# Phase 7 epilogue: reassigning the final norm's gain multiply between Pool and Vector, with a fused last tile

A Trainium2 kernel in raw Bass, reviewed for correctness before it was run.

## The reference

~~~python
import math
import jax, jax.numpy as jnp
from jax import lax
import numpy as np
D_MODEL = 1024
BATCH = 1
SEQ = 256
DEPTH = 1
DEC_BATCH = 1
DEC_SEQ = 512
PAST_LEN = 128
GRID_W = 64
NA_WIDTH = D_MODEL // 2
NA_HEAD_DIM = 64
NA_HEADS = NA_WIDTH // NA_HEAD_DIM
NA_KH = 8
NA_KW = 16
NA_QB = 16
NA_KB = 32
RWKV_WIDTH = D_MODEL - NA_WIDTH
RWKV_HEAD_DIM = 64
RWKV_HEADS = RWKV_WIDTH // RWKV_HEAD_DIM
DECAY_LORA = 64
ICLR_LORA = 64
GATE_LORA = 128
RWKV_SPLITS = (RWKV_WIDTH, RWKV_WIDTH, RWKV_WIDTH, DECAY_LORA, DECAY_LORA, ICLR_LORA, ICLR_LORA, GATE_LORA)
RWKV_IN = sum(RWKV_SPLITS)
IN_WIDTH = 3 * NA_WIDTH + RWKV_IN
N_GROUPS = 4
EXPERTS_PER_GROUP = 8
N_EXPERTS = N_GROUPS * EXPERTS_PER_GROUP
EXPERT_HIDDEN = 512
TOP_K_IN_GROUP = 2
MOE_BLOCK = 256
NORM_EPS = 1e-6
LNX_EPS = 64e-5
MASK_VALUE = -1e30
kernel_name = 'hybrid_na_rwkv7_hmoe_encoder'
def rms_norm(x, g):
    xf = x.astype(jnp.float32)
    y = xf * lax.rsqrt(jnp.mean(xf * xf, axis=-1, keepdims=True) + NORM_EPS)
    return (y * g.astype(jnp.float32)).astype(x.dtype)
def _na_column_tables():
    nqb = GRID_W // NA_QB
    qcols = np.arange(GRID_W).reshape(nqb, NA_QB)
    band_start = np.clip(np.arange(nqb) * NA_QB - NA_KW // 2, 0, GRID_W - NA_KB)
    colidx = band_start[:, None] + np.arange(NA_KB)[None, :]
    win_start = np.clip(qcols - NA_KW // 2, 0, GRID_W - NA_KW)
    kc = colidx[:, None, :]
    valid = (kc >= win_start[..., None]) & (kc < win_start[..., None] + NA_KW)
    dxidx = np.clip(kc - qcols[..., None] + NA_KW - 1, 0, 2 * NA_KW - 2)
    return colidx.astype(np.int32), valid, dxidx.astype(np.int32)
def neighbourhood_attention(q, k, v, rpb):
    bsz, seq, _ = q.shape
    rows = seq // GRID_W
    kh = min(NA_KH, rows)
    nqb = GRID_W // NA_QB
    colidx, valid, dxidx = _na_column_tables()
    shp = (bsz, rows, GRID_W, NA_HEADS, NA_HEAD_DIM)
    q, k, v = q.reshape(shp), k.reshape(shp), v.reshape(shp)
    rpb_t = jnp.transpose(rpb[:, :, dxidx], (0, 2, 3, 1, 4)).astype(jnp.float32)
    col_mask = jnp.asarray(np.where(valid, 0.0, MASK_VALUE), jnp.float32)[:, :, None, :]
    colidx_j = jnp.asarray(colidx)
    scale = NA_HEAD_DIM ** -0.5
    def row_step(args):
        i, q_row = args
        rs = jnp.clip(i - kh // 2, 0, rows - kh)
        k_r = lax.dynamic_slice_in_dim(k, rs, kh, axis=1)[:, :, colidx_j]
        v_r = lax.dynamic_slice_in_dim(v, rs, kh, axis=1)[:, :, colidx_j]
        dy = rs + jnp.arange(kh) - i + (NA_KH - 1)
        bias = rpb_t[:, :, :, dy, :]
        qb = q_row.reshape(bsz, nqb, NA_QB, NA_HEADS, NA_HEAD_DIM)
        s = jnp.einsum('bnqhd,bmnkhd->bhnqmk', qb, k_r).astype(jnp.float32) * scale + bias + col_mask
        p = jax.nn.softmax(s.reshape(bsz, NA_HEADS, nqb, NA_QB, kh * NA_KB), axis=-1).reshape(s.shape)
        o = jnp.einsum('bhnqmk,bmnkhd->bnqhd', p.astype(v.dtype), v_r)
        return o.reshape(bsz, GRID_W, NA_WIDTH)
    out = lax.map(row_step, (jnp.arange(rows), jnp.moveaxis(q, 1, 0)))
    return jnp.moveaxis(out, 0, 1).reshape(bsz, seq, NA_WIDTH)
def token_shift(z, mu):
    prev = jnp.pad(z[:, :-1], ((0, 0), (1, 0), (0, 0)))
    nxt = jnp.pad(z[:, 1:], ((0, 0), (0, 1), (0, 0)))
    return z + mu[0] * (prev - z) + mu[1] * (nxt - z)
def wkv7_scan(r, w, k, v, a, b, reverse):
    bsz, seq, nh, n = r.shape
    def step(S, inp):
        r_t, w_t, k_t, v_t, a_t, b_t = inp
        sa = jnp.einsum('bhvk,bhk->bhv', S, a_t)
        S = S * w_t[:, :, None, :] + sa[..., None] * b_t[:, :, None, :] + v_t[..., None] * k_t[:, :, None, :]
        return S, jnp.einsum('bhvk,bhk->bhv', S, r_t)
    S0 = jnp.zeros((bsz, nh, n, n), jnp.float32)
    xs = tuple(jnp.moveaxis(t, 1, 0) for t in (r, w, k, v, a, b))
    _, ys = lax.scan(step, S0, xs, reverse=reverse)
    return jnp.moveaxis(ys, 0, 1)
def rwkv7_direction(rh, k, vh, kk, xw, xa, w0, w2, a0, a2, k_a, r_k, reverse):
    bsz, seq, _ = k.shape
    heads = lambda t: t.reshape(bsz, seq, RWKV_HEADS, RWKV_HEAD_DIM)
    logw = -jax.nn.softplus(-(w0 + jnp.tanh(xw) @ w2)) - 0.5
    decay = jnp.exp(-jnp.exp(logw))
    a = jax.nn.sigmoid(a0 + xa @ a2)
    kdh = heads(k * (1.0 + (a - 1.0) * k_a))
    wkv = wkv7_scan(rh, heads(decay), kdh, vh, -kk, kk * heads(a), reverse)
    bonus = jnp.sum(rh * kdh * r_k, axis=-1, keepdims=True) * vh
    return wkv, bonus
def rwkv7_bidirectional(z, mu, w0, w2, a0, a2, g2, k_k, k_a, r_k, lnx_g, lnx_b):
    bsz, seq, _ = z.shape
    heads = lambda t: t.reshape(bsz, seq, RWKV_HEADS, RWKV_HEAD_DIM)
    z = token_shift(z.astype(jnp.float32), mu.astype(jnp.float32))
    cuts = [int(c) for c in np.cumsum(RWKV_SPLITS)[:-1]]
    r, k, v, xw_f, xw_b, xa_f, xa_b, xg = jnp.split(z, cuts, axis=-1)
    g = jax.nn.sigmoid(xg) @ g2.astype(jnp.float32)
    kk = heads(k * k_k)
    kk = kk / jnp.maximum(jnp.sqrt(jnp.sum(kk * kk, axis=-1, keepdims=True)), 1e-12)
    rh, vh = heads(r), heads(v)
    wkv_f, bonus_f = rwkv7_direction(rh, k, vh, kk, xw_f, xa_f, w0[0], w2[0], a0[0], a2[0], k_a, r_k, False)
    wkv_b, bonus_b = rwkv7_direction(rh, k, vh, kk, xw_b, xa_b, w0[1], w2[1], a0[1], a2[1], k_a, r_k, True)
    wkv = wkv_f + wkv_b
    mean = jnp.mean(wkv, axis=-1, keepdims=True)
    var = jnp.mean(jnp.square(wkv - mean), axis=-1, keepdims=True)
    y = ((wkv - mean) * lax.rsqrt(var + LNX_EPS)).reshape(bsz, seq, RWKV_WIDTH) * lnx_g + lnx_b
    y = y + (bonus_f + bonus_b).reshape(bsz, seq, RWKV_WIDTH)
    return y * g
def hmoe(h, rg_w, rg_b, re_w, re_b, w1, w3, w2):
    bsz, seq, d = h.shape
    hf = h.reshape(-1, d)
    n_tok = hf.shape[0]
    pg = jax.nn.softmax((hf @ rg_w + rg_b).astype(jnp.float32), axis=-1)
    gsel = jnp.argmax(pg, axis=-1)
    gw = jnp.max(pg, axis=-1, keepdims=True)
    le = (hf @ re_w + re_b).astype(jnp.float32).reshape(n_tok, N_GROUPS, EXPERTS_PER_GROUP)
    le = jnp.take_along_axis(le, gsel[:, None, None], axis=1)[:, 0]
    top_p, top_i = lax.top_k(jax.nn.softmax(le, axis=-1), TOP_K_IN_GROUP)
    top_p = top_p / jnp.sum(top_p, axis=-1, keepdims=True)
    eid = (gsel[:, None] * EXPERTS_PER_GROUP + top_i).reshape(-1)
    wts = (gw * top_p).reshape(-1)
    tok = jnp.repeat(jnp.arange(n_tok, dtype=jnp.int32), TOP_K_IN_GROUP)
    n_slot = eid.shape[0]
    order = jnp.argsort(eid)
    se = eid[order]
    counts = jnp.bincount(eid, length=N_EXPERTS)
    start = jnp.cumsum(counts) - counts
    pcounts = (counts + MOE_BLOCK - 1) // MOE_BLOCK * MOE_BLOCK
    pend = jnp.cumsum(pcounts)
    pstart = pend - pcounts
    pos = pstart[se] + jnp.arange(n_slot) - start[se]
    n_blocks = -(-n_slot // MOE_BLOCK) + N_EXPERTS
    buf_tok = jnp.zeros((n_blocks * MOE_BLOCK,), jnp.int32).at[pos].set(tok[order])
    buf_w = jnp.zeros((n_blocks * MOE_BLOCK,), jnp.float32).at[pos].set(wts[order])
    block_exp = jnp.minimum(jnp.searchsorted(pend, jnp.arange(n_blocks) * MOE_BLOCK, side='right'), N_EXPERTS - 1)
    def block_step(args):
        t, e, wt = args
        xb = hf[t]
        hid = jax.nn.silu(xb @ w1[e]) * (xb @ w3[e])
        return (hid @ w2[e]) * wt[:, None].astype(hf.dtype)
    yb = lax.map(block_step, (buf_tok.reshape(n_blocks, MOE_BLOCK), block_exp, buf_w.reshape(n_blocks, MOE_BLOCK)))
    out = jnp.zeros_like(hf).at[buf_tok].add(yb.reshape(-1, d))
    return out.reshape(bsz, seq, d)
def encoder_layer(x, c, ada_w, ada_b, norm1_g, norm2_g, w_in, na_rpb, rwkv_mu, rwkv_w0, rwkv_w2,
                  rwkv_a0, rwkv_a2, rwkv_g2, rwkv_kk, rwkv_ka, rwkv_rk, rwkv_lnx_g, rwkv_lnx_b, w_out,
                  router_g_w, router_g_b, router_e_w, router_e_b, exp_w1, exp_w3, exp_w2):
    mod = (jax.nn.silu(c) @ ada_w + ada_b)[:, None, :]
    sh1, sc1, g1, sh2, sc2, g2 = jnp.split(mod, 6, axis=-1)
    h = rms_norm(x, norm1_g) * (1 + sc1) + sh1
    z = h @ w_in
    q_a, k_a, v_a, z_r = jnp.split(z, [NA_WIDTH, 2 * NA_WIDTH, 3 * NA_WIDTH], axis=-1)
    att = neighbourhood_attention(q_a, k_a, v_a, na_rpb)
    rec = rwkv7_bidirectional(z_r, rwkv_mu, rwkv_w0, rwkv_w2, rwkv_a0, rwkv_a2, rwkv_g2,
                              rwkv_kk, rwkv_ka, rwkv_rk, rwkv_lnx_g, rwkv_lnx_b).astype(x.dtype)
    x = x + g1 * (jnp.concatenate([att, rec], axis=-1) @ w_out)
    h = rms_norm(x, norm2_g) * (1 + sc2) + sh2
    x = x + g2 * hmoe(h, router_g_w, router_g_b, router_e_w, router_e_b, exp_w1, exp_w3, exp_w2)
    return x
def setup_inputs(seed: int = 0) -> dict:
    key = jax.random.key(seed)
    ks = jax.random.split(key, 32)
    nrm = lambda i, shape, s: jax.random.normal(ks[i], shape, jnp.float32) * s
    L, D = DEPTH, D_MODEL
    return {
        'x_prompt': nrm(0, (BATCH, SEQ, D), 1.0),
        'x_sample': nrm(1, (DEC_BATCH, DEC_SEQ, D), 1.0),
        'c_prompt': nrm(2, (BATCH, D), 1.0),
        'c_sample': nrm(3, (DEC_BATCH, D), 1.0),
        'ada_w': nrm(4, (L, D, 6 * D), 0.5 * D ** -0.5),
        'ada_b': nrm(5, (L, 6 * D), 0.02),
        'norm1_g': 1.0 + nrm(6, (L, D), 0.05),
        'norm2_g': 1.0 + nrm(7, (L, D), 0.05),
        'w_in': nrm(8, (L, D, IN_WIDTH), D ** -0.5),
        'na_rpb': nrm(9, (L, NA_HEADS, 2 * NA_KH - 1, 2 * NA_KW - 1), 0.1),
        'rwkv_mu': jax.random.uniform(ks[10], (L, 2, RWKV_IN), jnp.float32, 0.0, 0.5),
        'rwkv_w0': jax.random.uniform(ks[11], (L, 2, RWKV_WIDTH), jnp.float32, -6.5, -1.5),
        'rwkv_w2': nrm(12, (L, 2, DECAY_LORA, RWKV_WIDTH), 0.1 * DECAY_LORA ** -0.5),
        'rwkv_a0': nrm(13, (L, 2, RWKV_WIDTH), 0.1),
        'rwkv_a2': nrm(14, (L, 2, ICLR_LORA, RWKV_WIDTH), 0.1 * ICLR_LORA ** -0.5),
        'rwkv_g2': nrm(15, (L, GATE_LORA, RWKV_WIDTH), GATE_LORA ** -0.5),
        'rwkv_kk': 0.85 + nrm(16, (L, RWKV_WIDTH), 0.05),
        'rwkv_ka': 1.0 + nrm(17, (L, RWKV_WIDTH), 0.05),
        'rwkv_rk': nrm(18, (L, RWKV_HEADS, RWKV_HEAD_DIM), 0.1),
        'rwkv_lnx_g': 1.0 + nrm(19, (L, RWKV_WIDTH), 0.05),
        'rwkv_lnx_b': nrm(20, (L, RWKV_WIDTH), 0.02),
        'w_out': nrm(21, (L, D, D), D ** -0.5),
        'router_g_w': nrm(22, (L, D, N_GROUPS), D ** -0.5),
        'router_g_b': nrm(23, (L, N_GROUPS), 0.01),
        'router_e_w': nrm(24, (L, D, N_EXPERTS), D ** -0.5),
        'router_e_b': nrm(25, (L, N_EXPERTS), 0.01),
        'exp_w1': nrm(26, (L, N_EXPERTS, D, EXPERT_HIDDEN), D ** -0.5),
        'exp_w3': nrm(27, (L, N_EXPERTS, D, EXPERT_HIDDEN), D ** -0.5),
        'exp_w2': nrm(28, (L, N_EXPERTS, EXPERT_HIDDEN, D), EXPERT_HIDDEN ** -0.5),
        'final_g': 1.0 + nrm(29, (D,), 0.05),
    }
def reference(x_prompt, x_sample, c_prompt, c_sample, ada_w, ada_b, norm1_g, norm2_g, w_in, na_rpb,
              rwkv_mu, rwkv_w0, rwkv_w2, rwkv_a0, rwkv_a2, rwkv_g2, rwkv_kk, rwkv_ka, rwkv_rk,
              rwkv_lnx_g, rwkv_lnx_b, w_out, router_g_w, router_g_b, router_e_w, router_e_b,
              exp_w1, exp_w3, exp_w2, final_g):
    def trunk(x, c):
        for l in range(DEPTH):
            x = encoder_layer(x, c, ada_w[l], ada_b[l], norm1_g[l], norm2_g[l], w_in[l], na_rpb[l],
                              rwkv_mu[l], rwkv_w0[l], rwkv_w2[l], rwkv_a0[l], rwkv_a2[l], rwkv_g2[l],
                              rwkv_kk[l], rwkv_ka[l], rwkv_rk[l], rwkv_lnx_g[l], rwkv_lnx_b[l], w_out[l],
                              router_g_w[l], router_g_b[l], router_e_w[l], router_e_b[l],
                              exp_w1[l], exp_w3[l], exp_w2[l])
        return rms_norm(x, final_g)
    y_prompt = trunk(x_prompt, c_prompt)
    y_sample = trunk(x_sample, c_sample)
    return (y_prompt, y_sample)
_drawn_inputs = setup_inputs
def setup_inputs(seed=0):
    import zlib
    import numpy as np
    out = dict(_drawn_inputs(seed))
    spreads = {}
    factors = {'norm1_g': 3.697,
     'norm2_g': 2.914,
     'na_rpb': 8.0,
     'rwkv_w2': 8.0,
     'rwkv_a0': 7.772,
     'rwkv_a2': 7.573,
     'rwkv_kk': 3.478,
     'rwkv_ka': 3.449,
     'rwkv_lnx_g': 6.252,
     'rwkv_lnx_b': 24.076,
     'router_g_b': 8.0,
     'router_e_b': 6.728}
    for name, (base, spread) in spreads.items():
        noise = np.random.default_rng([zlib.crc32(name.encode()), seed]).standard_normal(out[name].shape)
        drawn = base * np.exp(spread * noise) if base else spread * noise
        out[name] = __import__('jax').numpy.asarray(drawn.astype(out[name].dtype))
    for name, factor in factors.items():
        out[name] = (out[name] * factor).astype(out[name].dtype)
    return out
~~~

## The kernel before

This version passed the check below.

Parts that the change does not touch are left out, as marked.

~~~python
from contextlib import ExitStack
import numpy as np
import concourse.bass as bass
import concourse.mybir as mybir
f32 = mybir.dt.float32
f16 = mybir.dt.float16
i32 = mybir.dt.int32
u32 = mybir.dt.uint32
ALU = mybir.AluOpType
ACT = mybir.ActivationFunctionType
AX = mybir.AxisListType.X
P = 128
D = 1024
KD = D // P
T_S, T_P = 512, 256
NT_S, NT_P = T_S // P, T_P // P
NT = NT_S + NT_P
TOK = NT * P
W = 512
HD = 64
NH = W // HD
NPAIR = NH // 2
GW = 64
QB, KB = 16, 32
NQB = GW // QB
NZ = 15
ZLORA = 12
NE, EPG, NG = 32, 8, 4
HID = 512
KH = HID // P
BLK = 64
MAX_OVER = 2 * TOK // BLK
NBLK = NE + MAX_OVER
EPS = 1e-6
LNX_EPS = 64e-5
DECAY = float(np.exp(-0.5))
BIG = 3.0e38
U_SCALE = 2048.0
C = 64
# ... lines 40 to 50 left out
def constants():
# ... lines 52 to 70 left out
    c["c_eye"] = np.tile(np.eye(C, dtype=np.float32), (2, 1))
    c["c_eye16"] = np.tile(np.eye(C, dtype=np.float16), (2, 1))
# ... lines 73 to 80 left out
    c["c_eps"] = np.tile(np.array([EPS, LNX_EPS], np.float32), (P, 1))
# ... lines 82 to 84 left out
    for kind, n in enumerate((0, 1, 3)):
# ... lines 86 to 90 left out
        mask[kind] = np.tile(np.where(ok, 0.0, -1e30), (8, 1))
    c["c_window"] = np.ascontiguousarray(mask.transpose(1, 0, 2))
    e = np.arange(NE, dtype=np.float32)
    c["c_expert"] = np.tile(e, (P, 1))
    c["c_fall8"] = np.tile(8.0 - np.arange(8, dtype=np.float32), (P, 1))
    c["c_first"] = np.tile(e * BLK, (P, 1))
# ... lines 97 to 107 left out
def build(nc, A, O, upto=7):
    ctx = ExitStack()
    with ctx:
        sems = {}
        def sem(name):
            if name not in sems:
                sems[name] = nc.alloc_semaphore(name=name)
            return sems[name]
        def dram(name, shape, dt=f32):
            return nc.dram_tensor(name, shape, dt, kind="Internal").ap()
        ARENA = 53200
        arena = ctx.enter_context(nc.sbuf_tensor("arena", [P, ARENA], f32))
# ... lines 120 to 125 left out
        psum = ctx.enter_context(nc.psum_tensor("bank", [P, 8 * 512], f32))[:, :]
# ... lines 127 to 151 left out
        NWIN = 3
# ... lines 153 to 173 left out
        ZCOL = 3 * W
# ... lines 175 to 177 left out
        NCHUNK = 6 * D // 512
        ring = [("ada", c) for c in range(NCHUNK)] + [("wv", 0)]
        TMOD = len(order) - (NCHUNK - 4)
# ... lines 181 to 228 left out
        def pool_phase1(pool):
            nc.gpsimd.memset(siluT, 0.0).then_inc(sem("silu_zero"), 1)
        def act_phase1(act):
            own = Own(act, sem("act_own"))
# ... lines 233 to 253 left out
            for i, (kind, c, _) in enumerate(order):
# ... lines 255 to 265 left out
                else:
                    if i == 0:
                        act.wait_ge(sem("mu_ready"), 1)
                    dst = lz[:, c - ZLORA, :] if c >= ZLORA else zs[i % 2]
                    if c < ZLORA and i >= 5:
                        act.wait_ge(sem("z_tr"), i - 4)
                    nc.scalar.mul(dst[:, 0:T_S], b0, mu[:, c, 2:3]).then_inc(sem("proj_act"), 1)
                    nc.scalar.mul(dst[:, T_S:TOK], b1[:, 0:T_P], mu[:, c, 2:3]).then_inc(sem("proj_act"), 1)
                    if c < ZLORA and i >= 4:
                        act_z_evac(act, i - 1)
                if i == 15:
# ... lines 277 to 301 left out
        def dve_phase1(dve):
# ... lines 303 to 335 left out
            for i, (kind, c, _) in enumerate(order):
# ... lines 337 to 347 left out
                nc.vector.scalar_tensor_tensor(dst[:, T_S:TOK - 1], b1[:, 1:T_P], mu[:, c, 1:2], dst[:, T_S:TOK - 1], ALU.mult, ALU.add).then_inc(sem("z_ready"), 1)
                if c < ZLORA and i >= 4:
                    dve_z_evac(dve, i - 1)
        def pe_phase1(pe):
            def mod(i, r):
# ... lines 353 to 355 left out
                for k in range(2):
                    for q in range(4):
                        nc.tensor.matmul(bank[i % 2][32 * q:32 * q + 32, :], siluT[:, 2 * q + k, :], adaw[r % 2][:, 2 * q + k, :],
                                         start=(k == 0), stop=(k == 1 and q > 0), tile_position=(0, 32 * q))
                nc.tensor.matmul(bank[i % 2][0:32, :], sel[0:1, 2, 0:32], adab[r % 2][0:1, :],
                                 start=False, stop=True).then_inc(sem("mod_mm"), 1)
# ... lines 362 to 421 left out
        GR = [T_S // GW, T_P // GW]
        TOFF = [0, T_S]
# ... lines 424 to 469 left out
        def pool_phase2(pool):
            for d in range(2):
                other = slice(64 - d * 64, 128 - d * 64)
                nc.gpsimd.memset(w_lora[other, 2 * d:2 * d + 2, :], 0.0).then_inc(sem("lora_zero"), 1)
            pool.wait_ge(sem("lora_zero"), 2)
            own = Own(pool, sem("pool_own2"))
            for t in range(NT):
                nc.gpsimd.tensor_tensor(kkn[:, t, :], rkv[:, 1, t, :], kk_row, ALU.mult).then_inc(sem("kk_raw"), 1)
                pool.wait_ge(sem("kk_raw"), t + 1)
                if t:
                    pool.wait_ge(sem("kk_sum"), t)
                nc.gpsimd.tensor_tensor(sq2, kkn[:, t, :], kkn[:, t, :], ALU.mult).then_inc(sem("kk_sq"), 1)
                if t:
                    bonus_terms(pool, own, t - 1)
            bonus_terms(pool, own, NT - 1)
        def bonus_terms(pool, own, t):
            pool.wait_ge(sem("key_ready"), t + 1)
            if t:
                pool.wait_ge(sem("bonus_read"), t)
            nc.gpsimd.tensor_tensor(bon, sg[:, t % 2, 0, 2, :], sg[:, t % 2, 1, 2, :], ALU.add).then_inc(sem("keys_added"), 1)
            pool.wait_ge(sem("keys_added"), t + 1)
            own.link(nc.gpsimd.tensor_tensor(bon, bon, rkv[:, 0, t, :], ALU.mult))
            nc.gpsimd.tensor_tensor(bon, bon, rk_row, ALU.mult).then_inc(sem("bonus_ready"), 1)
        def act_phase2(act):
            nc.scalar.activation(lz[:, 0, :], lz[:, 0, :], ACT.Tanh).then_inc(sem("lz_act"), 1)
# ... lines 495 to 564 left out
        NSC = 6
        AT, AO = 4, 6
# ... lines 567 to 569 left out
        NI = len(items)
        nmax, psum_row, pinv = (take(NI) for _ in range(3))
        assert top[0] <= at_lz + 3 * TOK
        KIND = [0, 1, 1, 2]
# ... lines 574 to 580 left out
        def pool_phase3(pool):
            for i, (g, n, h) in enumerate(items):
                nq, nk = GR[g] * QB, GR[g] * KB
                pool.wait_ge(sem("p_inv"), i + 1)
                nc.gpsimd.tensor_scalar(sc[i % NSC][0:nq, 0:nk], sc[i % NSC][0:nq, 0:nk], pinv[0:nq, i:i + 1], None, ALU.mult).then_inc(sem("p_ready"), 1)
        def act_phase3(act):
            for i in range(NI + AO):
# ... lines 588 to 593 left out
                if AT <= i < NI + AT:
# ... lines 595 to 599 left out
                    nc.scalar.copy(pT[j % 2][:, 0:n_t], bank[3 + j % 2][:, 0:n_t]).then_inc(sem("pT_ready"), 1)
                if i >= AO and (i - AO) % 2 == 1:
                    j = i - AO
                    g, n, h = items[j]
# ... lines 604 to 624 left out
        def pe_phase3(pe):
            for i in range(NI + AO):
# ... lines 627 to 644 left out
                if i >= AO:
# ... lines 646 to 649 left out
                    pe.wait_ge(sem("pT_ready"), j + 1)
                    if h == 0 and (g, n) != (0, 0):
                        pe.wait_ge(sem(f"band_in{g}{n}"), 16 * GR[g])
                    if j >= 4 and h % 2 == 0:
                        pe.wait_ge(sem("o_ready"), j // 2 - 1)
                    for s in range(2 - g):
# ... lines 656 to 683 left out
        STEPS = len(steps)
        N0 = 2 * NT_S
        fresh = (0, N0)
        SQ, XP = 5, 5
# ... lines 688 to 708 left out
        def pool_phase4(pool):
            own = Own(pool, sem("pool_own4"))
            for i in range(2):
                nc.gpsimd.memset(stp[i].rearrange("p d j c -> p (d j c)"), 0.0).then_inc(sem("zero4"), 1)
            pool.wait_ge(sem("consts4_in"), 80)
            def rows(k):
# ... lines 715 to 717 left out
                if k >= 3:
                    pool.wait_ge(sem("st_mm"), k - 2)
                last = own.done(nc.gpsimd.tensor_tensor(tb[:, 0], kkn[:, t, :], sgw[k % 2][:, 1, :], ALU.mult))
                pool.wait_ge(sem("exps"), 3 * k + 2)
                own.wait(last)
                nc.gpsimd.tensor_tensor(tb[:, 0], tb[:, 0], cinv, ALU.mult).then_inc(sem("btok_ready"), 1)
                nc.gpsimd.tensor_tensor(tb[:, 1], sgw[k % 2][:, 2, :], cinv, ALU.mult).then_inc(sem("ktok_ready"), 1)
                if k:
                    pool.wait_ge(sem("tr_mm"), 4 * k)
                nc.gpsimd.tensor_tensor(tok_r, rkv[:, 0, t, :], cin, ALU.mult).then_inc(sem("rtok_ready"), 1)
            def first_x(k):
                pool.wait_ge(sem("nt_ready"), k + 1)
                if k:
                    pool.wait_ge(sem("x_mm"), XP * (k - 1) + 1)
                e16 = eye16.unsqueeze(1).to_broadcast([P, NH, C])
                nc.gpsimd.tensor_tensor(xs[0].rearrange("p g j c -> p (g j) c"), nm[0].rearrange("p g j r c -> p (g j) r c")[:, :, 0, :],
                                        e16, ALU.add).then_inc(sem("x0_ready"), 1)
                la = Lb[k % 3].rearrange("p e j c -> p (e j) c")[:, :, 0:C]
                nc.gpsimd.tensor_tensor(la, la, eye.unsqueeze(1).to_broadcast([P, NH, C]), ALU.subtract).then_inc(sem("less_eye"), 1)
            rows(0)
            first_x(0)
            for n in range(STEPS):
# ... lines 740 to 742 left out
                if n == N0 + 1:
                    pool.wait_ge(sem("y_mean"), 1)
                    centre(nc.gpsimd, y_of(0), nrm4[:, 0:NT_S * NH]).then_inc(sem("y_centred"), 1)
                    v4, bon = v_of(0)
                    own.done(nc.gpsimd.tensor_tensor(v4, v4, bon, ALU.mult))
                if n == N0 + 3:
                    pool.wait_ge(sem("y_rstd"), 1)
                    scale_shift(nc.gpsimd, own, 0)
            pool.wait_ge(sem("y_ready"), STEPS)
            v4, bon = v_of(1)
            nc.gpsimd.tensor_tensor(v4, v4, bon, ALU.mult).then_inc(sem("v_bonus"), 1)
            pool.wait_ge(sem("row5_ready"), 12)
            pool.wait_ge(sem("sel5_in"), 32)
            for g in range(2):
                nc.gpsimd.tensor_tensor(ss_row[:, g, 1, :], ss_row[:, g, 1, :], n2_row, ALU.mult)
        def tiles_of(g):
            return slice(0, NT_S) if g == 0 else slice(NT_S, NT)
# ... lines 760 to 777 left out
        def act_phase4(act):
# ... lines 779 to 792 left out
            def bk_out(k, q):
                act.wait_ge(sem("tr_mm"), 4 * k + q + 1)
                if k and q == 0:
                    act.wait_ge(sem("L_mm"), 2 * k)
                nc.scalar.copy(bkT[:, q], bank[q].rearrange("p (j c) -> p j c", j=NPAIR)).then_inc(sem("bkT_ready"), 1)
# ... lines 798 to 1013 left out
        def pe_phase4(pe):
# ... lines 1015 to 1057 left out
            def square(n, l):
                was = nm[0] if l == 1 else nm[1 + (l - 1) % 2]
                for g in range(2):
                    if l == 1 and g == 0:
                        pe.wait_ge(sem("m0_ready"), n + 1)
                        pe.wait_ge(sem("nm_act"), SQ * n)
                    if l == 1 and g == 1:
                        pe.wait_ge(sem("nm_dve"), (SQ - 1) * n)
                    if l > 1 and (g == 0 or l == SQ):
                        pe.wait_ge(sem("nm_act"), SQ * n + l - 1)
                    if l > 1 and (g == 1 or l == SQ):
                        pe.wait_ge(sem("nm_dve"), (SQ - 1) * n + l - 1)
                    for j in range(NPAIR):
                        for half in HALF2:
# ... lines 1072 to 1076 left out
                            else:
                                at = (g * NPAIR + j) * C
                                ins = mm(bank[5][half, at:at + C], nt, m, g == 0 and j == 0)
                    if l < SQ or g == 1:
                        ins.then_inc(sem("sq_mm"), 1)
# ... lines 1082 to 1104 left out
            def through(m, L, q, src, crossed=0):
                for turn in range(2):
                    if turn and crossed:
                        pe.wait_ge(sem("crossed_mm"), crossed)
                    for j in range(NPAIR):
# ... lines 1110 to 1138 left out
            def advance(m):
                t, f, _ = steps[m]
                pe.wait_ge(sem("u1_ready"), m + 1)
                for j in range(NPAIR):
                    for q, src in ((0, u1), (1, rkv[:, 2, t, :])):
                        for s, half in enumerate(HALF2):
                            for e, out in enumerate(HALF2):
                                ins = mm(bank[2 + (f ^ s)][out, j * C:(j + 1) * C], tok_bk[m % 3][half, q, hcol(2 * j + e)], src[half, hcol(2 * j + e)],
                                         j == 0 and q == 0)
                ins.then_inc(sem("st_mm"), 1)
            def outcome(m):
# ... lines 1150 to 1217 left out
        top[0] = base5
        x2 = take(NT * D).rearrange("p (t d) -> p t d", t=NT)
        g2_row = take(2 * D).rearrange("p (g d) -> p g d", g=2)
        wts = take(NT * 2).rearrange("p (t k) -> p t k", k=2)
        pos_i = take(NT * 2).bitcast(i32).rearrange("p (t k) -> p t k", k=2)
        base6 = top[0]
        NSLOT = 3
        WEXP = 2 * KD * HID + KH * D
# ... lines 1226 to 1270 left out
        def sp_phase5(sp):
# ... lines 1272 to 1278 left out
            for t in range(NT):
                sp.dma_start(x2[:, t, :], x_tile[t]).then_inc(sem("x5_in"), 16)
            unused = y_dram[NE * BLK:, :].rearrange("(p s) (j n) -> p (s j) n", p=P, n=512)
            sp.dma_start(unused, zero.unsqueeze(1).to_broadcast([P, MAX_OVER * BLK // P * 2, 512])).then_inc(sem("unused_zero"), 16)
# ... lines 1283 to 1300 left out
        def pool_phase5(pool):
            nc.gpsimd.memset(zero, 0.0).then_inc(sem("zero5"), 1)
            pool.wait_ge(sem("slots_zero"), 16)
            pool.wait_ge(sem("consts5_in"), 16 * 10)
            pool.wait_ge(sem("pos_ready"), 1)
            for t in range(NT):
                for k in range(2):
                    nc.gpsimd.indirect_dma_start(slot_dram, bass.IndirectOffsetOnAxis(ap=pos_i.bitcast(u32)[:, t, k:k + 1], axis=0),
                                                 token_i[:, t:t + 1], None).then_inc(sem("slot_out"), 16)
            pool.wait_ge(sem("slot_out"), 16 * 2 * NT)
        def act_phase5(act):
            own = Own(act, sem("act_own5"))
            for t in range(NT):
                act.wait_ge(sem("x2_ready"), t + 1)
                if t:
                    own.wait(own.n)
                own.link(nc.scalar.activation(sq5, x2[:, t, :], ACT.Square, scale=1.0 / 32.0, accum_out=stat5[:, t, 0:1]))
                own.done(nc.scalar.activation(stat5[:, t, 1:2], stat5[:, t, 0:1], ACT.Sqrt, bias=eps[:, 0:1]))
                if t:
# ... lines 1320 to 1331 left out
        MODS = [(2, g1_row, None), (3, ss_row, 0), (4, ss_row, 1), (5, g2_row, None)]
        def dve_phase5(dve):
# ... lines 1334 to 1336 left out
            def residual(t):
# ... lines 1338 to 1345 left out
                own.wait(k)
                nc.vector.tensor_tensor(x2[:, t, :], x2[:, t, :], tmp, ALU.add).then_inc(sem("x2_ready"), 1)
            def norm(t):
                dve.wait_ge(sem("act_own5"), 2 * t + 2)
                own.link(nc.vector.reciprocal(stat5[:, t, 2:3], stat5[:, t, 1:2]))
                own.link(nc.vector.scalar_tensor_tensor(h2[t % 2], x2[:, t, :], stat5[:, t, 2:3], ss_row[:, group(t), 1, :], ALU.mult, ALU.mult))
                nc.vector.tensor_tensor(h2[t % 2], h2[t % 2], ss_row[:, group(t), 0, :], ALU.add).then_inc(sem("h2_ready"), 1)
            def scores(t):
# ... lines 1354 to 1470 left out
        HALF = HID // 2
        idx_o = take(1).bitcast(i32)
        LOOP = 2 * NSLOT
        idx_c = [take(1).bitcast(i32) for _ in range(LOOP)]
        xg = [take(D) for _ in range(2)]
        xT = [take(KD * BLK).rearrange("p (k c) -> p k c", k=KD) for _ in range(2)]
        sil, hid = take(HALF), take(HALF)
        hidT = take(HALF).rearrange("p (c n t) -> p c n t", c=2, n=2)
        yb = [take(HID) for _ in range(2)]
        top6 = top[0]
        assert top6 <= ARENA - 2 * WEXP
        y_v = y_dram.rearrange("s (j n) -> s j n", j=2)
        CREDIT = 3
        class Main:
            over = ""
            credit = CREDIT
            def __init__(self, e, u, n, wn, sn, qn):
                self.q, self.qn = u % LOOP, qn
                self.e, self.n, self.w, self.wn, self.s, self.sn = e, n, u % NSLOT, wn, u % 2, sn
                self.first_slot = e * BLK
            def sem(self, name):
                return sem(name)
        class Over:
            over = "over_"
            credit = 0
            def __init__(self, m, e=None):
                self.e, self.n, self.w, self.wn, self.s, self.sn = e, m, 0, m, 0, m
                self.q, self.qn = 0, m
                self.first_slot = m * BLK + NE * BLK
            def sem(self, name):
                return sem("over_" + name)
        def turns(eng, body, ahead=0, pairs=False):
            whole = (NE - ahead) // LOOP
            def block(i, u):
                return Main(i * LOOP + u, u, i * LOOP + u, i * (LOOP // NSLOT) + u // NSLOT, i * (LOOP // 2) + u // 2, i + u // LOOP)
            with eng.Fori(0, whole) as i:
                for u in range(LOOP):
                    body(block(i, u), *([block(i, u + 1)] if pairs else []))
            for u in range(NE - whole * LOOP):
                last = whole * LOOP + u == NE - 1
                body(block(whole, u), *([None if last else block(whole, u + 1)] if pairs else []))
        def overflow(eng, body, with_expert=False):
            count = eng.value_load(over_dram[0:1, 1:2], min_val=0, max_val=MAX_OVER)
            with eng.If(count > 0):
                with eng.Fori(0, count) as m:
                    e = eng.value_load(over_dram[bass.ds(m, 1), 0:1], min_val=0, max_val=NE - 1) if with_expert else None
                    body(Over(m, e))
            with eng.Else():
                pass
        WEIGHTS = (("h1_mm", w1_s, w1_v), ("h3_mm", w3_s, w3_v), ("y_mm6", w2_s, w2_v))
        def sp_phase6(sp):
            for k in range(NSLOT):
                for name in ("h1_mm", "h3_mm") + (("y_mm6",) if k == 2 else ()):
                    sp.sem_inc(sem(f"{name}_w{k}"), 16)
            for k in range(LOOP):
                sp.dma_start(idx_c[k][0:BLK, :], slot_dram[k * BLK:(k + 1) * BLK, :]).then_inc(sem(f"idx_in{k}"), 16)
            for k in range(2):
                sp.dma_start(w2_s[k], w2_v[k]).then_inc(sem(f"y_mm6_w{k}"), 16)
            def ahead(c):
                static = isinstance(c.n, int)
                if not static or c.n + LOOP < NE:
                    sp.wait_ge(sem(f"xg_in{c.s}"), 16 * c.sn + 16)
                    sp.dma_start(idx_c[c.q][0:BLK, :], slot_dram[bass.ds(c.first_slot + LOOP * BLK, BLK), :]).then_inc(sem(f"idx_in{c.q}"), 16)
                if not static or c.n + NSLOT < NE:
                    for name, slot, view in WEIGHTS:
                        sp.wait_ge(sem(name), CREDIT + c.n + 1)
                        sp.dma_start(slot[c.w], one(view, c.e + NSLOT)).then_inc(sem(f"{name}_w{c.w}"), 16)
            turns(sp, ahead, ahead=NSLOT)
            def over(c):
                sp.wait_ge(sem("over_y_out0"), 32 * c.n + 16)
                sp.dma_start(idx_o[0:BLK, :], slot_dram[bass.ds(c.first_slot, BLK), :]).then_inc(c.sem("idx_in0"), 16)
                for name, slot, view in WEIGHTS:
                    sp.dma_start(slot[0], one(view, c.e)).then_inc(c.sem(f"{name}_w0"), 16)
            sp.wait_ge(sem("y_mm6"), CREDIT + NE)
            overflow(sp, over, with_expert=True)
        def pool_phase6(pool):
            def gather(c):
                pool.wait_ge(c.sem(f"idx_in{c.q}"), 16 * c.qn + 16)
                if not c.over:
                    pool.wait_ge(sem("xT_mm"), CREDIT + c.n - 1)
                pool.sem_inc(sem("pool_turn"), 1)
                idx = idx_o if c.over else idx_c[c.q]
                nc.gpsimd.indirect_dma_start(xg[c.s][0:BLK, :], None, h2_dram,
                                             bass.IndirectOffsetOnAxis(ap=idx.bitcast(u32)[0:BLK, :], axis=0)).then_inc(c.sem(f"xg_in{c.s}"), 16)
            turns(pool, gather)
            overflow(pool, gather)
        def act_phase6(act):
            for name in ("y_out0", "y_out1", "over_y_out0"):
                act.sem_inc(sem(name), 16)
            for name in ("xT_ready", "sil_ready", "hidT_ready"):
                act.sem_inc(sem(name), CREDIT)
            def rows(c):
                k = c.credit + c.n + 1
                act.wait_ge(c.sem("xT_mm"), k)
                if not c.over:
                    act.wait_ge(sem("h3_mm"), k - 2)
                nc.scalar.copy(xT[c.s], bank[0].rearrange("p (k c) -> p k c", k=KD)).then_inc(c.sem("xT_ready"), 1)
            def body(c, after=None):
                k = c.credit + c.n + 1
                act.wait_ge(c.sem("h1_mm"), k)
                if not c.over:
                    act.wait_ge(sem("hid_ready"), k - 1)
                nc.scalar.activation(sil, bank[1 + 2 * c.s][:, 0:HALF], ACT.Silu).then_inc(c.sem("sil_ready"), 1)
                if after:
                    rows(after)
                act.wait_ge(c.sem("hidT_mm"), k)
                if not c.over:
                    act.wait_ge(sem("y_mm6"), k - 1)
                nc.scalar.copy(hidT, bank[5][:, 0:HALF].rearrange("p (c n t) -> p c n t", c=2, n=2)).then_inc(c.sem("hidT_ready"), 1)
                act.wait_ge(c.sem("y_ready6"), k)
                for j in range(2):
                    act.dma_start(y_v[bass.ds(c.first_slot, BLK), j, :], yb[c.s][j * BLK:(j + 1) * BLK, :]).then_inc(c.sem(f"y_out{c.s}"), 16)
            rows(Main(0, 0, 0, 0, 0, 0))
            turns(act, body, ahead=1, pairs=True)
            act.wait_ge(sem("y_out0"), 16 + 32 * NE // 2)
            act.wait_ge(sem("y_out1"), 16 + 32 * NE // 2)
            def over(c):
                rows(c)
                body(c)
                act.wait_ge(sem("over_y_out0"), 32 * c.n + 48)
            overflow(act, over)
        def dve_phase6(dve):
            for name in ("hid_ready", "y_ready6"):
                dve.sem_inc(sem(name), CREDIT)
            def body(c):
                k = c.credit + c.n + 1
                dve.wait_ge(c.sem("sil_ready"), k)
                dve.wait_ge(c.sem("h3_mm"), k)
                if not c.over:
                    dve.wait_ge(sem("hidT_mm"), k - 1)
                nc.vector.tensor_tensor(hid, bank[2 + 2 * c.s][:, 0:HALF], sil, ALU.mult).then_inc(c.sem("hid_ready"), 1)
                dve.wait_ge(c.sem("y_mm6"), k)
                if not c.over:
                    dve.wait_ge(sem(f"y_out{c.s}"), 32 * c.sn + 16)
                nc.vector.tensor_copy(yb[c.s], bank[6 + c.s]).then_inc(c.sem("y_ready6"), 1)
            turns(dve, body)
            overflow(dve, body)
        def pe_phase6(pe):
            for name in ("xT_mm", "h1_mm", "h3_mm", "hidT_mm", "y_mm6"):
                pe.sem_inc(sem(name), CREDIT)
            def rows(c):
                k = c.credit + c.n + 1
                pe.wait_ge(c.sem(f"xg_in{c.s}"), 16 * c.sn + 16)
                if not c.over:
                    pe.wait_ge(sem("xT_ready"), k - 1)
                pe.sem_inc(sem("pe_turn"), 1)
                for j in range(KD):
                    ins = nc.tensor.transpose(bank[0][:, j * BLK:(j + 1) * BLK], xg[c.s][0:BLK, j * P:(j + 1) * P], ident[0:BLK, 0:BLK])
                ins.then_inc(c.sem("xT_mm"), 1)
            def body(c, after=None):
                k = c.credit + c.n + 1
                pe.wait_ge(c.sem("xT_ready"), k)
                for name, slot, b, free in (("h1_mm", w1_s, 1, "sil_ready"), ("h3_mm", w3_s, 2, "hid_ready")):
                    pe.wait_ge(c.sem(f"{name}_w{c.w}"), 16 * c.wn + 16)
                    if not c.over:
                        pe.wait_ge(sem(free), k - 2)
                    for j in range(KD):
                        for n in range(2):
                            ins = nc.tensor.matmul(bank[b + 2 * c.s][BLK * n:BLK * n + BLK, 0:HALF], xT[c.s][:, j, :],
                                                   slot[c.w][:, j, n * HALF:(n + 1) * HALF], start=(j == 0), stop=(j == KD - 1))
                    ins.then_inc(c.sem(name), 1)
                if after:
                    rows(after)
                pe.wait_ge(c.sem("hid_ready"), k)
                if not c.over:
                    pe.wait_ge(sem("hidT_ready"), k - 1)
                for j in range(2):
                    ins = nc.tensor.transpose(bank[5][:, j * P:(j + 1) * P], hid[:, j * P:(j + 1) * P], ident)
                ins.then_inc(c.sem("hidT_mm"), 1)
                pe.wait_ge(c.sem("hidT_ready"), k)
                pe.wait_ge(c.sem(f"y_mm6_w{c.w}"), 16 * c.wn + 16)
                if not c.over:
                    pe.wait_ge(sem("y_ready6"), k - 2)
                for j in range(KH):
                    for n in range(2):
                        ins = nc.tensor.matmul(bank[6 + c.s][BLK * n:BLK * n + BLK, :], hidT[:, j % 2, j // 2, :],
                                               w2_s[c.w][:, j, n * 512:(n + 1) * 512], start=(j == 0), stop=(j == KH - 1))
                ins.then_inc(c.sem("y_mm6"), 1)
            def over(c):
                rows(c)
                body(c)
            rows(Main(0, 0, 0, 0, 0, 0))
            turns(pe, body, ahead=1, pairs=True)
            overflow(pe, over)
        top[0] = base6
        f_row = take(D)
        sq7 = take(D)
        stat7 = take(NT * 4).rearrange("p (t m) -> p t m", t=NT)
        assert top[0] <= ARENA - 2 * WEXP
        top[0] = ARENA - 2 * WEXP
        ya = [[take(D) for _ in range(2)] for _ in range(NT)]
        yo = [take(D) for _ in range(NT)]
        y_out_v = [O[1][0, t * P:(t + 1) * P, :] for t in range(NT_S)] + [O[0][0, t * P:(t + 1) * P, :] for t in range(NT_P)]
        def sp_phase7(sp):
            sp.dma_start(f_row, A["final_row"].partition_broadcast(P)).then_inc(sem("final_in"), 16)
            for t in range(NT):
                sp.wait_ge(sem("final_odd" if t % 2 else "final_even"), t // 2 + 1)
                sp.dma_start(y_out_v[t], yo[t]).then_inc(sem("final_out"), 16)
            sp.wait_ge(sem("final_out"), 16 * NT)
        def pool_phase7(pool):
            for t in range(NT):
                for k in range(2):
                    nc.gpsimd.indirect_dma_start(ya[t][k], None, y_dram,
                                                 bass.IndirectOffsetOnAxis(ap=pos_i.bitcast(u32)[:, t, k:k + 1], axis=0)).then_inc(sem(f"rows_in{t}"), 16)
            pool.wait_ge(sem("final_in"), 16)
            for t in range(0, NT, 2):
                pool.wait_ge(sem("unit_ready"), t + 1)
                nc.gpsimd.tensor_tensor(yo[t], yo[t], f_row, ALU.mult).then_inc(sem("final_even"), 1)
        def act_phase7(act):
            own = Own(act, sem("act_own7"))
            def first_row(t):
                act.wait_ge(sem(f"rows_in{t}"), 32)
                nc.scalar.mul(ya[t][0], ya[t][0], wts[:, t, 0:1]).then_inc(sem("first_scaled"), 1)
            def unit(t):
                act.wait_ge(sem("root_inv"), t + 1)
                nc.scalar.mul(yo[t], x2[:, t, :], stat7[:, t, 2:3]).then_inc(sem("unit_ready"), 1)
            first_row(0)
            first_row(1)
            for t in range(NT):
                act.wait_ge(sem("joined"), t + 1)
                if t:
                    own.wait(own.n)
                own.link(nc.scalar.activation(sq7, x2[:, t, :], ACT.Square, scale=1.0 / 32.0, accum_out=stat7[:, t, 0:1]))
                own.done(nc.scalar.activation(stat7[:, t, 1:2], stat7[:, t, 0:1], ACT.Sqrt, bias=eps[:, 0:1]))
                if t + 2 < NT:
                    first_row(t + 2)
                if t:
                    unit(t - 1)
            unit(NT - 1)
        def dve_phase7(dve):
            own = Own(dve, sem("dve_own7"))
            dve.wait_ge(sem("final_in"), 16)
            def join(t):
                a, b = ya[t]
                dve.wait_ge(sem(f"rows_in{t}"), 32)
                dve.wait_ge(sem("first_scaled"), t + 1)
                own.link(nc.vector.scalar_tensor_tensor(a, b, wts[:, t, 1:2], a, ALU.mult, ALU.add))
                own.link(nc.vector.tensor_tensor(a, a, g2_row[:, group(t), :], ALU.mult))
                nc.vector.tensor_tensor(x2[:, t, :], x2[:, t, :], a, ALU.add).then_inc(sem("joined"), 1)
            def root(t):
                dve.wait_ge(sem("act_own7"), 2 * t + 2)
                nc.vector.reciprocal(stat7[:, t, 2:3], stat7[:, t, 1:2]).then_inc(sem("root_inv"), 1)
            def scaled(t):
                dve.wait_ge(sem("unit_ready"), t + 1)
                nc.vector.tensor_tensor(yo[t], yo[t], f_row, ALU.mult).then_inc(sem("final_odd"), 1)
            for t in range(NT):
                join(t)
                if t:
                    root(t - 1)
                if t >= 3 and t % 2:
                    scaled(t - 2)
            root(NT - 1)
            scaled(NT - 1)
        def run_phase(sp=None, pool=None, act=None, dve=None, pe=None):
            with nc.Block() as block:
                for engine, own_program in ((block.sync, sp), (block.gpsimd, pool), (block.scalar, act), (block.vector, dve), (block.tensor, pe)):
                    if own_program is not None:
                        engine(own_program)
            nc.clear_and_free_semaphores(list(sems.values()))
            sems.clear()
            nc.all_engine_barrier()
        for programs in ((sp_phase1, pool_phase1, act_phase1, dve_phase1, pe_phase1),
                         (sp_phase2, pool_phase2, act_phase2, dve_phase2, pe_phase2),
                         (sp_phase3, pool_phase3, act_phase3, dve_phase3, pe_phase3),
                         (sp_phase4, pool_phase4, act_phase4, dve_phase4, pe_phase4),
                         (sp_phase5, pool_phase5, act_phase5, dve_phase5, pe_phase5),
                         (sp_phase6, pool_phase6, act_phase6, dve_phase6, pe_phase6),
                         (sp_phase7, pool_phase7, act_phase7, dve_phase7, None))[:upto]:
            run_phase(*programs)
def layout(inputs):
    a = {k: np.ascontiguousarray(np.asarray(v)) for k, v in inputs.items()}
    a["c_cols"] = np.ascontiguousarray(np.stack([a.pop("c_sample")[0], a.pop("c_prompt")[0]], -1)
                                       .reshape(KD, P, 2).transpose(1, 0, 2))
    a["mu"] = np.ascontiguousarray(a.pop("rwkv_mu")[0].reshape(2, NZ, P).transpose(2, 1, 0))
    rpb = a.pop("na_rpb")[0]
    pad = np.pad(rpb, ((0, 0), (0, 0), (16, 16)))
    i, m = np.arange(8)[:, None, None, None], np.arange(8)[None, None, :, None]
    qc, kc = np.arange(QB)[None, :, None, None], np.arange(KB)[None, None, None, :]
    bias = np.stack([pad[:, m - i + 7, kc + off - qc + 15 + 16] for off in (0, -8, -16)])
    a["bias"] = np.ascontiguousarray(bias.reshape(3, NH, P, 8 * KB).transpose(0, 2, 1, 3))
    a["router_w"] = np.ascontiguousarray(np.concatenate([a.pop("router_g_w")[0], a.pop("router_e_w")[0]], 1)
                                         .reshape(KD, P, NG + NE).transpose(1, 0, 2))
    a["router_b"] = np.concatenate([a.pop("router_g_b")[0], a.pop("router_e_b")[0]])
    a["final_row"] = a.pop("final_g")
    a.update(constants())
    return a
def program(nc, inputs, upto=7):
    arrays = {f"in_{k}": v for k, v in layout(inputs).items()}
    A = {k[3:]: nc.dram_tensor(k, v.shape, mybir.dt.from_np(v.dtype), kind="ExternalInput").ap() for k, v in arrays.items()}
    O = [nc.dram_tensor("y_prompt", (1, T_P, D), f32, kind="ExternalOutput").ap(),
         nc.dram_tensor("y_sample", (1, T_S, D), f32, kind="ExternalOutput").ap()]
    build(nc, A, O, upto)
    return arrays
def kernel(**inputs):
    import concourse.bacc as bacc
    from concourse.bass_utils import run_bass_kernel_spmd
    nc = bacc.Bacc("TRN2", target_bir_lowering=False, num_devices=1)
    arrays = program(nc, inputs)
    r = run_bass_kernel_spmd(nc, [arrays], core_ids=[0])
    return r.results[0]["y_prompt"], r.results[0]["y_sample"]
~~~

## The change

The final RMS norm writes six output tiles, and each needs a per-row inverse root and a multiply by the gain row. The change gives Pool the gain multiply of tiles 0 to 4, so the Vector engine is left with the joins and reciprocals. For the last tile, Vector does both multiplies in one `scalar_tensor_tensor` straight from `x2`. This shortens the tail by removing the hop from Vector to Scalar and back.

~~~diff
--- before.py
+++ after.py
@@ -1663,20 +1663,23 @@
         y_out_v = [O[1][0, t * P:(t + 1) * P, :] for t in range(NT_S)] + [O[0][0, t * P:(t + 1) * P, :] for t in range(NT_P)]
         def sp_phase7(sp):
             sp.dma_start(f_row, A["final_row"].partition_broadcast(P)).then_inc(sem("final_in"), 16)
             for t in range(NT):
-                sp.wait_ge(sem("final_odd" if t % 2 else "final_even"), t // 2 + 1)
+                if t == NT - 1:
+                    sp.wait_ge(sem("last_ready"), 1)
+                else:
+                    sp.wait_ge(sem("final_ready"), t + 1)
                 sp.dma_start(y_out_v[t], yo[t]).then_inc(sem("final_out"), 16)
             sp.wait_ge(sem("final_out"), 16 * NT)
         def pool_phase7(pool):
             for t in range(NT):
                 for k in range(2):
                     nc.gpsimd.indirect_dma_start(ya[t][k], None, y_dram,
                                                  bass.IndirectOffsetOnAxis(ap=pos_i.bitcast(u32)[:, t, k:k + 1], axis=0)).then_inc(sem(f"rows_in{t}"), 16)
             pool.wait_ge(sem("final_in"), 16)
-            for t in range(0, NT, 2):
+            for t in range(NT - 1):
                 pool.wait_ge(sem("unit_ready"), t + 1)
-                nc.gpsimd.tensor_tensor(yo[t], yo[t], f_row, ALU.mult).then_inc(sem("final_even"), 1)
+                nc.gpsimd.tensor_tensor(yo[t], yo[t], f_row, ALU.mult).then_inc(sem("final_ready"), 1)
         def act_phase7(act):
             own = Own(act, sem("act_own7"))
             def first_row(t):
                 act.wait_ge(sem(f"rows_in{t}"), 32)
@@ -1695,9 +1698,8 @@
                 if t + 2 < NT:
                     first_row(t + 2)
                 if t:
                     unit(t - 1)
-            unit(NT - 1)
         def dve_phase7(dve):
             own = Own(dve, sem("dve_own7"))
             dve.wait_ge(sem("final_in"), 16)
             def join(t):
@@ -1709,19 +1711,15 @@
                 nc.vector.tensor_tensor(x2[:, t, :], x2[:, t, :], a, ALU.add).then_inc(sem("joined"), 1)
             def root(t):
                 dve.wait_ge(sem("act_own7"), 2 * t + 2)
                 nc.vector.reciprocal(stat7[:, t, 2:3], stat7[:, t, 1:2]).then_inc(sem("root_inv"), 1)
-            def scaled(t):
-                dve.wait_ge(sem("unit_ready"), t + 1)
-                nc.vector.tensor_tensor(yo[t], yo[t], f_row, ALU.mult).then_inc(sem("final_odd"), 1)
             for t in range(NT):
                 join(t)
                 if t:
                     root(t - 1)
-                if t >= 3 and t % 2:
-                    scaled(t - 2)
             root(NT - 1)
-            scaled(NT - 1)
+            dve.wait_ge(sem("root_inv"), NT)
+            nc.vector.scalar_tensor_tensor(yo[NT - 1], x2[:, NT - 1, :], stat7[:, NT - 1, 2:3], f_row, ALU.mult, ALU.mult).then_inc(sem("last_ready"), 1)
         def run_phase(sp=None, pool=None, act=None, dve=None, pe=None):
             with nc.Block() as block:
                 for engine, own_program in ((block.sync, sp), (block.gpsimd, pool), (block.scalar, act), (block.vector, dve), (block.tensor, pe)):
                     if own_program is not None:
~~~

## The check

The check is the build for the chip, then a run in the instruction-level simulator with its race detector on. The run must end, and the outputs must be finite and agree with the reference within bounds. The ways it can end:

A. it passes
B. a data race: two accesses to the same memory (SBUF, PSUM or DRAM) that nothing orders, a PSUM bank conflict among them
C. a semaphore race: a wait that different increments can meet, or an increment or clear that is not ordered with a wait and can change what the wait sees
D. deadlock or hang: instructions wait on each other for ever, whether the build finds the cycle, the simulator stops, or the run times out
E. NaN or inf turns up in an output or on the way
F. wrong values: finite, but they differ from the reference by more than the check allows
G. a read of memory that was never written or still holds another tile's data, or an access out of bounds
H. the build refuses the kernel: no space, an operand or instruction that the hardware rules do not allow, or a check of the builder such as low-precision accumulation
I. the chip stops the program with an error

## The review, before the run

`NT` is 6. Only the phase 7 programs for SP, Pool, Act and DVE change.

**Least trusted place: the fused last instruction on DVE.** It reads `x2[:, 5, :]`, `stat7[:, 5, 2:3]` and `f_row`, and writes `yo[5]`.
- `stat7[:, 5, 2:3]` comes from the reciprocal in `root(5)`, the DVE instruction directly before it. The Trainium skill's VectorE page warns that a `[P,1]` statistic used as the next operation's scalar reads stale without a semaphore. Here `dve.wait_ge(sem("root_inv"), NT)` stands between them. `root_inv` gets one increment per `root(t)`, t = 0..5, so 6 is reached only when `root(5)` completes.
- `x2[:, 5, :]` is written by `join(5)` on the same engine, with no direct self-wait. The order runs through Act. `join(5)` raises `joined` to 6, Act waits `joined >= 6` before Square and Sqrt of tile 5, and these take `act_own7` to 12. `root(5)` waits `act_own7 >= 2 * 5 + 2 = 12`. The write is therefore ordered before the read.
- `f_row` is covered by `dve.wait_ge(sem("final_in"), 16)` at the top of the DVE program.
- `yo[5]` has no other writer now that `unit(NT - 1)` is gone. The instruction fills all of it, so nothing unwritten is read.
- The operand form matches the `scalar_tensor_tensor` in phase 5's `norm`, with a `[P,1]` scalar and two SBUF tensors. All operands start at partition 0, so no quadrant rule is touched.

**Semaphore counts.**
- `unit_ready`: Act runs `unit(t - 1)` for t = 1..5, giving 5 increments. Pool waits 1..5 over `range(NT - 1)`. No wait for 6 remains, because `scaled` is removed.
- `final_ready`: Pool gives 5 increments in order. SP waits 1..5 for t = 0..4.
- `last_ready`: one increment from DVE, one wait of 1 on SP.
- `root_inv`: 6 increments. Act waits up to 5 and DVE waits 6, so the last increment is still observed before the phase's clear.
- `act_own7`: two per tile, 12 in all, waited by `root(5)`.
- `first_scaled` and `joined`: 6 increments each, waited to 6.
- `final_out`: SP waits for 96, which covers all six stores before the block ends.
- Each changed counter has one producing engine, so no mixed increments can satisfy a wait early.

**Buffers.**
- `yo[t]`, t = 0..4: Act writes it in `unit(t)`, Pool multiplies in place after `unit_ready >= t+1`, and SP reads after `final_ready >= t+1`. Every hop is ordered, and each tile has its own `yo`.
- Pool's multiply reads the same partitions it writes, and no Pool instruction reads another's output, so core skew does not matter.
- Concurrent reads of `f_row` by Pool and DVE, and of `x2` by Act and DVE, are harmless.

**Deadlock.** Pool's fifth multiply needs `unit(4)`. That needs `root_inv >= 5`, which is `root(4)`, run by DVE after `join(5)`. `join(5)` needs `first_row(5)`, which Act issues in trip t = 3, and the gathers Pool queued before any multiply. `root(4)` needs `act_own7 >= 10`, from Act's trip 4. `root(5)` needs trip 5's Sqrt, which Act issues before `unit(4)`. DVE no longer waits on `unit_ready`, so the graph loses an edge. SP takes tile 5 last, and `last_ready` does not depend on SP's stores or on the waits before them. There is no cycle.

**Numerics.** `(x2 * rstd) * f_row` keeps the earlier multiplication order in fp32. The output mapping `y_out_v` is unchanged.

**Build.** No allocation changes. One semaphore name replaces another, and no reference to `scaled`, `final_even` or `final_odd` remains. No PSUM is touched.

Chances: A 95%, B 2%, C 1%, D 0.5%, E 0.3%, F 0.4%, G 0.3%, H 0.4%, I 0.1%.

Forecast: A

## The result

The version passed the check. It also gave the right result on a Trainium2 chip.

## An earlier try

An earlier version of this change deadlocked:

~~~text
DeadlockException: Deadlock detected!
simulate(): machine quiescent with 5 timeline(s) still parked — deadlock:
  core 0 I-13125: parked on SemWait { wait: SyncWait { sync_type: semaphore, id: 101, ant_name: Some("final_ready"), wait_mode: sem_ge_imm, wait_value: Some(6), wait_reg: None }, receive_overhead_ns: 0 }
  core 0 I-13293: parked on SemWait { wait: SyncWait { sync_type: semaphore, id: 97, ant_name: Some("barrier_Pool_Activation_PE_DVE_SP_release"), wait_mode: sem_ge_imm, wait_value: Some(1), wait_reg: None }, receive_overhead_ns: 4 }
  core 0 I-13295: parked on SemWait { wait: SyncWait { sync_type: semaphore, id: 97, ant_name: Some("barrier_Pool_Activation_PE_DVE_SP_release"), wait_mode: sem_ge_imm, wait_value: Some(1), wait_reg: None }, receive_overhead_ns: 12 }
  core 0 I-13297: parked on SemWait { wait: SyncWait { sync_type: semaphore, id: 97, ant_name: Some("barrier_Pool_Activation_PE_DVE_SP_release"), wait_mode: sem_ge_imm, wait_value: Some(1), wait_reg: None }, receive_overhead_ns: 11 }
[cut]
~~~

From that version to this one:

~~~diff
--- before.py
+++ after.py
@@ -1658,19 +1658,22 @@
         stat7 = take(NT * 4).rearrange("p (t m) -> p t m", t=NT)
         assert top[0] <= ARENA - 2 * WEXP
         top[0] = ARENA - 2 * WEXP
         ya = [[take(D) for _ in range(2)] for _ in range(NT)]
         yo = [take(D) for _ in range(NT)]
         y_out_v = [O[1][0, t * P:(t + 1) * P, :] for t in range(NT_S)] + [O[0][0, t * P:(t + 1) * P, :] for t in range(NT_P)]
         def sp_phase7(sp):
             sp.dma_start(f_row, A["final_row"].partition_broadcast(P)).then_inc(sem("final_in"), 16)
             for t in range(NT):
-                sp.wait_ge(sem("final_ready"), t + 1)
+                if t == NT - 1:
+                    sp.wait_ge(sem("last_ready"), 1)
+                else:
+                    sp.wait_ge(sem("final_ready"), t + 1)
                 sp.dma_start(y_out_v[t], yo[t]).then_inc(sem("final_out"), 16)
             sp.wait_ge(sem("final_out"), 16 * NT)
         def pool_phase7(pool):
             for t in range(NT):
                 for k in range(2):
                     nc.gpsimd.indirect_dma_start(ya[t][k], None, y_dram,
                                                  bass.IndirectOffsetOnAxis(ap=pos_i.bitcast(u32)[:, t, k:k + 1], axis=0)).then_inc(sem(f"rows_in{t}"), 16)
             pool.wait_ge(sem("final_in"), 16)
             for t in range(NT - 1):
~~~

## Which parts matter

Each of these was run through the same check:

- the change without its part at lines 1667 to 1667 (from `sp.wait_ge(sem("final_odd" if t % 2 else "final_even"), t // 2 + 1)`) of the kernel before: deadlocked ("DeadlockException: Deadlock detected! / simulate(): machine quiescent with 5 timeline(s) still parked — deadlock: /   core 0 I-13115: parked on SemWait { wait: SyncWait { sync_type: semaphore, id: 101, ant_name: Some("final_even"), wait_mode: sem_ge_imm, wait_value: Some(1), wait_reg: None }, receive_overhead_ns: 0 }")
- the change without its part at lines 1676 to 1678 (from `for t in range(0, NT, 2):`) of the kernel before: deadlocked ("DeadlockException: Deadlock detected! / simulate(): machine quiescent with 5 timeline(s) still parked — deadlock: /   core 0 I-13115: parked on SemWait { wait: SyncWait { sync_type: semaphore, id: 101, ant_name: Some("final_ready"), wait_mode: sem_ge_imm, wait_value: Some(1), wait_reg: None }, receive_overhead_ns: 0 }")
- the change without its part at lines 1713 to 1715 (from `def scaled(t):`) of the kernel before: passed the check

## Why

**The last tile's hand-off to SP.** `NT` is 6. Pool's loop `for t in range(NT - 1)` raises `final_ready` five times. SP waits for it at 1 to 5, then takes tile 5 under `sp.wait_ge(sem("last_ready"), 1)`. DVE's `scalar_tensor_tensor` into `yo[NT - 1]` raises that semaphore once. Each counter has one producer, and its increments match its highest wait.

The earlier try decides this place. It differed only in SP's wait, which was `final_ready` at `t + 1` for every tile, so it asked for 6 on the last trip. The tool message shows a timeline parked on `final_ready` with `wait_value: Some(6)`.

In code order, Pool ends its loop after its fifth increment. DVE's last instruction raised `last_ready`, for which nobody waited. No instruction remained that could raise `final_ready` a sixth time. SP's wait stands in its loop, before the end of its program. The other timelines printed are parked on the barrier's release, which fits engines that had finished and were waiting for SP. The cause is a missing increment, not a cycle among data dependencies.

**Names on both sides.** Two runs with a part left out hung on the wait for the first tile.
- With SP's old line, SP waits for `final_even` at 1, while the changed Pool raises only `final_ready`.
- With Pool's old lines, SP waits for `final_ready` at 1, while Pool raises `final_even`.

The SP and Pool edits need each other. The run that kept `def scaled(t)` passed, because its calls were gone and it emitted nothing.

**The scalar of the fused instruction.** `stat7[:, NT - 1, 2:3]` is written by the reciprocal in `root(NT - 1)`, the DVE engine instruction just before its reader. `dve.wait_ge(sem("root_inv"), NT)` orders the two. Each of the six calls of `root` gives one increment, so the value 6 includes the last reciprocal. The Trainium skill, in "VectorE: DVE Perf Modes", reports stale reads of such a `[P,1]` operand when no semaphore stands between the two. A version without this wait was not run.

**The tensor of the fused instruction.** `join(5)` writes `x2[:, 5, :]` on the same engine. The order runs through Act: `joined` reaches 6, Act's Square and Sqrt of tile 5 follow, and `root(5)` waits for `act_own7` at 12. DVE's code has no wait on `joined` itself. `f_row` is covered by the `final_in` wait at the top of `dve_phase7`.

**Writers of `yo[5]`.** The change removes `unit(NT - 1)`, so Act no longer writes that tile and DVE is its only writer. Had the call stayed, Act and DVE would both write `yo[5]` after the same `root_inv` count, with nothing between them. That version was not run.

**Tiles 0 to 4.** Act's `unit(t)` writes `yo[t]`. Pool waits for `unit_ready` at `t + 1` and multiplies in place. SP waits for `final_ready` at `t + 1` and stores. `unit` runs for tiles 0 to 4, which gives the five increments Pool needs.

**Numbers.** The product is still `x2` times the inverse root, then times the gain row, all in fp32 tiles. The passed check shows agreement within its bounds, not bit equality.

**Not settled.** No run removes the `root_inv` wait or restores `unit(NT - 1)`, so their need is argued from the code. The class `Own` is in left-out lines; two counts per tile is read from `2 * t + 2`. No timing is shown, so any gain in speed is open.

## On a chip

This version also gave the right result on a Trainium2 chip. For other kernels, a simulator pass alone may leave open whether a `[P,1]` statistic read by the next Vector instruction is current on silicon, and here the `root_inv` wait orders that read. This rests on the skill's VectorE page and the code; how the simulator treats the kernel without the wait was not run.

## The review in hindsight

The review forecast a pass and was right. The step that decided it is the count "Pool gives 5 increments in order. SP waits 1..5 for t = 0..4", followed by "`last_ready`: one increment from DVE, one wait of 1 on SP". The earlier try failed at exactly that count, with SP asking for a sixth `final_ready`.

The place it named as least trusted, the fused DVE instruction, was closed with real values: `root_inv` at 6, `act_own7` at 12, and the order of `x2` carried through Act. No run above takes one of its waits away, so the need for them stands on the code.

One remark is loose: "One semaphore name replaces another". Two names, `final_even` and `final_odd`, gave way to `final_ready` and `last_ready`. The counts in the review already treat both new names, so nothing depended on it.

## What to carry to other kernels

When work on one tile moves to another engine, recount every semaphore on both sides: the number of increments after the new loop bound against the highest value any engine waits for. A consumer loop that still runs over all tiles while the producer's loop lost its last trip hangs on that last trip when nothing else raises its semaphore. Here the exceptional tile has its own semaphore, and the consumer had to wait for that one too. When a semaphore is renamed, change the producer and the consumer together. Where a `[P,1]` statistic feeds the next Vector instruction, look for a wait between them.
